# A change to a kernel

A Trainium2 kernel in Tile. Each change is traced through the code before it is run; then its result is given, and at the end why.

## The inputs

From the reference program:

~~~python
D_MODEL = 1024
BATCH = 1
SEQ = 2048
DEPTH = 1
N_META = 16
EPS = 1e-6
A_HEADS = 4
A_DK = 128
A_DV = 128
A_CONV = 4
A_CHUNK = 64
A_WK = A_HEADS * A_DK
A_WV = A_HEADS * A_DV
B_HEADS = 4
B_DK = 128
B_DV = 128
B_CHUNK = 16
B_WK = B_HEADS * B_DK
B_WV = B_HEADS * B_DV
PROJ_SPLITS = (A_WK, A_WK, A_WV, A_HEADS, A_HEADS, A_WV, B_WK, B_WK, B_WV, B_WV, D_MODEL, D_MODEL)
PROJ_WIDTH = sum(PROJ_SPLITS)
kernel_name = 'hybrid_gdn_hgrn2_gated_merge'
_first_inputs = setup_inputs
_narrow_inputs = setup_inputs
~~~

The reference program's inputs, by name, type and shape:

~~~text
x: float32 [1, 2048, 1024]
meta_tokens: float32 [16, 1024]
norm_w: float32 [1, 1024]
w_in: float32 [1, 1024, 6152]
conv_w: float32 [1, 4, 1536]
a_log: float32 [1, 4]
dt_bias: float32 [1, 4]
gnorm_a: float32 [1, 128]
gnorm_b: float32 [1, 128]
hgrn_lower_bounds: float32 [1, 512]
w_branch_a: float32 [1, 512, 1024]
w_branch_b: float32 [1, 512, 1024]
w_out: float32 [1, 1024, 1024]
final_norm_w: float32 [1024]
~~~

## The kernel

This version passes the check below. Parts that the changes do not touch are left out, as marked.

~~~python
from contextlib import ExitStack
from itertools import chain
import concourse.bass as bass
import concourse.tile as tile
from concourse import mybir
from concourse._compat import with_exitstack
F32 = mybir.dt.float32
F16 = mybir.dt.float16
U8 = mybir.dt.uint8
I32 = mybir.dt.int32
AF = mybir.ActivationFunctionType
ALU = mybir.AluOpType
AX = mybir.AxisListType
P = 128
D = 1024
KT = D // P
H = 4
NM = 16
TAPS = 4
EPS = 1e-6
XS = 1024.0
WS_EXP = 15
MS = 16384.0
TINY = 1e-30
YA, YB = 2.0 ** -20, 2.0 ** -19
OFS = 3000
AHEAD = 400
EARLY = 3
LV = 6
NTB = 1
YB_ = 3
HALF = (2, 6)
MOST = (0, 3, 6)
GATES = ("ga0", "ga1", "gb0", "gb1")
EVEN = (0, 2, 4, 6)
FIRST = (0, 1, 3, 4, 6)
DK = 128.0
OFF_Q, OFF_K, OFF_V, OFF_BA, OFF_Z = 0, 512, 1024, 1536, 1544
OFF_BQ, OFF_BF, OFF_BI, OFF_BG = 2056, 2568, 3080, 3592
OFF_GA, OFF_GB = 4104, 5128
LEVELS = [1, 2, 4, 8, 16, 32, 64]
C16 = {"ident": (0, 128), "gt": (128, 256), "le": (256, 384), "ones": (384, 512), "neg": (512, 1024)}
C32 = {"ident": (0, 128), "ones": (128, 256), "eye16": (256, 272), "nstrict": (272, 288),
       "lowb": (288, 320), "mA": (320, 321), "mB": (321, 322)}
@with_exitstack
def hybrid_kernel(ctx: ExitStack, tc: tile.TileContext, x, meta_tokens, norm_w, w_in, conv_w, a_log,
                  dt_bias, gnorm_a, gnorm_b, w_branch_a, w_branch_b, w_out, final_norm_w,
                  cst, out):
    nc = tc.nc
    V, A, G, T, SY = nc.vector, nc.scalar, nc.gpsimd, nc.tensor, nc.sync
    xf = x[0]
    of = out[0]
    seq = xf.shape[0]
    NCH = seq // P + 1
    NP_ = seq // (2 * P)
    NW = NCH * H
    cp = ctx.enter_context(tc.tile_pool(name="cp", bufs=1))
    wp = ctx.enter_context(tc.tile_pool(name="wp", bufs=6))
    sp = ctx.enter_context(tc.tile_pool(name="sp", bufs=3))
    tp = ctx.enter_context(tc.tile_pool(name="tp", bufs=2))
    xp = ctx.enter_context(tc.tile_pool(name="xp", bufs=2))
    ap = ctx.enter_context(tc.tile_pool(name="ap", bufs=1))
    ps = ctx.enter_context(tc.tile_pool(name="ps", bufs=2, space=bass.MemoryType.PSUM))
    dp = ctx.enter_context(tc.tile_pool(name="dp", bufs=1, space=bass.MemoryType.DRAM))
    k16 = cp.tile([P, 1024], F16, name="k16")
    k32 = cp.tile([P, 322], F32, name="k32")
    SY.dma_start(k32, cst[:, 1024 + 11 * 64:])
    def c16(n):
        a, b = C16[n]
        return k16[:, a:b]
    def c32(n):
        a, b = C32[n]
        return k32[:, a:b]
    A.preload_act_table_set("natural_log_exp_and_others")
    id32 = c32("ident")
    one = c32("ones")[:, 0:1]
    def psd(name="d"):
        return ps.tile([P, 512], F32, tag="d", name=name, bufs=3)
    def pse(name="e"):
        return ps.tile([P, 512], F32, tag="e", name=name, bufs=2)
    def pss(name="s"):
        return ps.tile([P, 512], F32, tag="s", name=name, bufs=2)
    def pso(name="o"):
        return ps.tile([P, 512], F32, tag="o", name=name, bufs=1)
    def raw_t(name, tag="raw"):
        return ap.tile([P, H, TAPS - 1 + 2 * P], F32, tag=tag, name=name, bufs=2 if tag == "raw" else 3)
    def acc_t(name):
        return raw_t(name, "acc").rearrange("p h i -> p (h i)")[:, :D]
    def rsqrt(dst, src, n, tag):
        t = tp.tile([P, n], F32, tag=f"rs{tag}", name=f"rs{tag}")
        V.tensor_scalar(dst.bitcast(I32), src.bitcast(I32), -0.5, float(0x5F3759DF), ALU.mult, ALU.add)
        for _ in range(3):
            V.tensor_tensor(t, dst, dst, ALU.mult)
            V.scalar_tensor_tensor(t, t, -0.5, src, ALU.mult, ALU.mult)
            V.scalar_tensor_tensor(dst, t, 1.5, dst, ALU.add, ALU.mult)
    def rows_to_cols(dst, src, n):
        st = tp.tile([n, P], F32, tag="r2c", name="r2c", bufs=1)
        SY.dma_start(st, src)
        pt = pss("r2cp")
        T.transpose(pt[:, :n], st, id32[:n, :n])
        V.tensor_copy(dst, pt[:, :n])
    nw = cp.tile([P, KT], F32, name="nw")
    rows_to_cols(nw, norm_w.rearrange("o (k p) -> (o k) p", p=P), KT)
    def load_small():
        cw = cp.tile([P, TAPS, 12], F32, name="cw")
        rows_to_cols(cw.rearrange("p j b -> p (j b)"), conv_w[0].rearrange("j (b p) -> (j b) p", p=P), TAPS * 12)
        gna = cp.tile([P, 1], F32, name="gna")
        gnb = cp.tile([P, 1], F32, name="gnb")
        SY.dma_start(gna, gnorm_a.rearrange("o p -> p o"))
        SY.dma_start(gnb, gnorm_b.rearrange("o p -> p o"))
        hv = cp.tile([1, 2, H], F32, name="hv")
        SY.dma_start(hv[:, 0, :], a_log)
        SY.dma_start(hv[:, 1, :], dt_bias)
        hb = cp.tile([P, 2, H], F32, name="hb")
        hbp = pss("hbp")
        T.matmul(hbp[:, :2 * H], c32("ones")[0:1, :], hv.rearrange("o a h -> o (a h)"), start=True, stop=True)
        V.tensor_copy(hb.rearrange("p a h -> p (a h)"), hbp[:, :2 * H])
        return cw, gna, gnb, hb
    def scale_of(stats, nt, tag):
        sc = cp.tile([P, 2], F32, name=f"sc_{tag}")
        s = sc[:, 0:1]
        np_ = psd("np")
        T.matmul(np_[:, 0:nt], c32("ones"), stats[:, :nt], start=True, stop=True)
        V.tensor_reduce(s, np_[:, 0:nt], AX.X, ALU.add)
        V.tensor_scalar(s.bitcast(I32), s.bitcast(I32), -0.5, float(0x5F3759DF + (WS_EXP << 23)), ALU.mult, ALU.add)
        V.tensor_scalar(s.bitcast(I32), s.bitcast(I32), 0x7F800000, None, ALU.bitwise_and)
        V.tensor_scalar(sc[:, 1:2], s, XS, None, ALU.mult)
        V.reciprocal(sc[:, 1:2], sc[:, 1:2])
        return sc
    def load_begin(parts, rows, tag, pool=None):
        w = (pool or wp).tile([P, KT, 2, 512], F16, tag="w", name=f"w_{tag}")
        raw = w.rearrange("p k a n -> p k (a n)").bitcast(F32)
        for (i0, src) in parts:
            SY.dma_start(raw[:, i0:i0 + 4, :], src)
        return w, raw, rows, tag
    def stats_steps(begun, dve=()):
        w, raw, rows, tag = begun
        stats = tp.tile([P, KT], F32, tag="stats", name="stats", bufs=4)
        for k in range(0, KT, 2):
            g = slice(k, k + 2)
            if k in dve:
                V.tensor_reduce(stats[:, g], raw[:, g, :], AX.X, ALU.max, apply_absolute_value=True)
                if rows is not None:
                    V.tensor_tensor(stats[:, g], stats[:, g], rows[:, g], ALU.mult)
                V.tensor_tensor(stats[:, g], stats[:, g], stats[:, g], ALU.mult)
            else:
                for j in (k, k + 1):
                    junk = sp.tile([P, 512], F16, tag="junk", name="junk", bufs=1)
                    sc = rows[:, j:j + 1] if rows is not None else 1.0
                    A.activation(junk, raw[:, j, :], AF.Square, scale=sc, accum_out=stats[:, j:j + 1])
            yield
        return w, raw, rows, tag, stats
    def split_steps(begun, dve=(), scale=None):
        E = scale or V
        w, raw, rows, tag, stats = begun
        sc = scale_of(stats, KT, tag)
        for k in range(KT):
            t = sp.tile([P, 512], F32, tag="st", name="wsc")
            if rows is not None:
                E.tensor_scalar(t, raw[:, k, :], rows[:, k:k + 1], sc[:, 0:1], ALU.mult, ALU.mult)
            else:
                V.tensor_scalar(t, raw[:, k, :], sc[:, 0:1], None, ALU.mult)
            A.activation(w[:, k, 0, :], t, AF.Copy)
            (V if k in dve else G).tensor_tensor(w[:, k, 1, :], t, w[:, k, 0, :], ALU.subtract)
            yield
        return w, sc[:, 1:2], sc[:, 0:1]
    def prepare(begun, dst, dve=((), ())):
        wsl[dst] = yield from split_steps((yield from stats_steps(begun, dve[0])), dve[1],
                                             G if dst in GATES else V)
        if dst in GATES:
            V.tensor_scalar(hu[:, GATES.index(dst):GATES.index(dst) + 1], wsl[dst][1], 0.5, None, ALU.mult)
    def run_steps(steps, n=None):
        for _ in (steps if n is None else range(n)):
            if n is not None and next(steps, steps) is steps:
                return
    def in_begin(off, tag, pool=None):
        ap = w_in[0][:, off:off + 512].rearrange("(k p) n -> p k n", p=P)
        return load_begin([(0, ap[:, 0:4, :]), (4, ap[:, 4:8, :])], nw, tag, pool)
    def br_begin(w, g, tag):
        ap = w[0].rearrange("(k p) n -> p k n", p=P)
        return load_begin([(0, ap[:, :, 0:512]), (4, ap[:, :, 512:1024])], g.broadcast_to([P, KT]), tag)
    def out_begin(i, pool):
        ap = w_out[0][:, i * 512:(i + 1) * 512].rearrange("(k p) n -> p k n", p=P)
        return load_begin([(0, ap[:, 0:4, :]), (4, ap[:, 4:8, :])], None, f"o{i}", pool)
    xs_d = [dp.tile([P, KT, 2, P if i == 0 else 2 * P], F16, name=f"xs_d{i}") for i in range(NP_ + 1)]
    ya_d = [dp.tile([P, H, 2, P], F16, name=f"ya_d{c}") for c in range(NCH)]
    yb_d = [dp.tile([P, H, 2, P], F16, name=f"yb_d{c}") for c in range(NCH)]
    uy = cp.tile([P, 2], F32, name="uy")
    ba = cp.tile([P, NCH, 2 * H], F32, name="ba")
    SPLITS = ((0, 0), (0, 1), (1, 0))
    def tok_major(po, xt, c0, wt, cols=512):
        for j in range(0, 512, cols):
            n = 0
            for k in range(KT):
                for (xa, wa) in SPLITS:
                    T.matmul(po[:, j:j + cols], xt[:, k, xa, c0:c0 + P], wt[:, k, wa, j:j + cols], start=(n == 0),
                             stop=(n == 23))
                    n += 1
    def ch_major(po, xt, c0, ncol, wt, h):
        n = 0
        for k in range(KT):
            for (xa, wa) in SPLITS:
                T.matmul(po, wt[:, k, wa, h * P:(h + 1) * P], xt[:, k, xa, c0:c0 + ncol],
                         start=(n == 0), stop=(n == 23))
                n += 1
    def heads(t):
        return t.rearrange("p (h i) -> p h i", h=H)
    cg = ExitStack()
    gp = cg.enter_context(tc.tile_pool(name="gp", bufs=1))
    wsl, beg = {}, {}
    hist = gp.tile([P, 3, H, TAPS - 1], F32, name="hist")
    G.memset(hist, 0.0)
    hu = cp.tile([P, 4], F32, name="hu")
    def conv(n, xt, pidx, dst, later=False, tag=None):
        nc_ = 1 if pidx == 0 else 2
        ntok = nc_ * P
        b = "qkv".index(n)
        raw = raw_t("raw", tag or ("raw" if n == "k" else "acc"))
        V.tensor_copy(raw[:, :, 0:TAPS - 1], hist[:, b])
        w = wsl[n][0]
        for g in range(2):
            pq = psd("pc")
            for j in range(2):
                if pidx == 0:
                    ch_major(pq[:, j * 256:j * 256 + NM], xt, P - NM, NM, w, 2 * g + j)
                else:
                    ch_major(pq[:, j * 256:(j + 1) * 256], xt, 0, 256, w, 2 * g + j)
            src = pq.rearrange("p (j i) -> p j i", j=2)
            if pidx == 0:
                A.activation(raw[:, 2 * g:2 * g + 2, TAPS - 1 + P - NM:TAPS - 1 + P], src[:, :, :NM], AF.Copy)
            else:
                with tc.high_priority(offset=OFS):
                    A.activation(raw[:, 2 * g:2 * g + 2, TAPS - 1:], src, AF.Copy)
        if pidx == 0:
            G.memset(raw[:, :, 0:TAPS - 1 + P - NM], 0.0)
        V.tensor_copy(hist[:, b], raw[:, :, ntok:ntok + TAPS - 1])
        def rows(h, j):
            return raw[:, h, j:j + ntok].rearrange("p (c i) -> p c i", c=nc_)
        for h in range(H):
            def wv(j):
                return cw[:, j, 4 * b + h:4 * b + h + 1]
            av = dst[:, h, 0:nc_]
            A.activation(av, rows(h, TAPS - 1), AF.Copy, scale=wv(TAPS - 1))
            for j in range(TAPS - 1):
                V.scalar_tensor_tensor(av, rows(h, j), wv(j), av, ALU.mult, ALU.add)
        def silu():
            th = raw[:, :, 0:ntok].rearrange("p h (c i) -> p h c i", c=nc_)
            for h in range(0, H, 2):
                A.activation(th[:, h:h + 2], dst[:, h:h + 2, 0:nc_], AF.Tanh, scale=0.5)
                V.scalar_tensor_tensor(dst[:, h:h + 2, 0:nc_], th[:, h:h + 2], 1.0, dst[:, h:h + 2, 0:nc_], ALU.add, ALU.mult)
        if later:
            return silu
        silu()
    def pair_tile(i):
        t = wp.tile([P, KT, 2, 512], F16, tag="w", name=f"pair{i}")
        t = t.rearrange("p k a n -> p (k a n)").bitcast(F32)
        kq = t[:, 0:2 * D].rearrange("p (h c a i) -> p h c a i", h=H, c=2, a=2)
        v = t[:, 2 * D:3 * D].rearrange("p (h c i) -> p h c i", h=H, c=2)
        lp = t[:, 3 * D:4 * D].rearrange("p (h a i) -> p h a i", h=H, a=2)
        return {"kq": kq, "k": kq[:, :, :, 0, :], "q": kq[:, :, :, 1, :], "v": v, "lp": lp}
    def xpair(p):
        t = xp.tile([P, KT, 2, 2 * P], F16, tag="x", name="x")
        SY.dma_start(t, xs_d[p + 1])
        return t
    def gate_tiles(c):
        if c % 3:
            t = raw_t("mix").rearrange("p h i -> p (h i)")[:, :D], acc_t("tb")
        else:
            t = mp.tile([P, 2, D], F32, tag="xm", name="gx")
            t = t[:, 0], t[:, 1]
        return [x.rearrange("p (a n) -> p a n", a=2) for x in t]
    def gate(c, xt, which, t, parts=(0, 1)):
        c0 = ((c - 1) % 2) * P
        for i in parts:
            n = f"g{which}{i}"
            j = 2 * "ab".index(which) + i
            pg = psd("pgate")
            tok_major(pg, xt, c0, wsl[n][0], 256 if c < 4 else 512)
            A.activation(t[:, i, :], pg, AF.Tanh, scale=hu[:, j:j + 1])
        return t
    bw = gp.tile([P, 2, KT, 2 * H], F16, name="bw")
    bst = gp.tile([P, KT, 2 * H], F32, name="bst")
    def load_ba():
        SY.dma_start(bst, w_in[0][:, OFF_BA:OFF_BA + 2 * H].rearrange("(k p) n -> p k n", p=P))
        stats = tp.tile([P, KT], F32, tag="stats", name="stats", bufs=4)
        sq = sp.tile([P, 512], F32, tag="st", name="sq")
        V.tensor_tensor(bst, bst, nw.unsqueeze(2).broadcast_to([P, KT, 2 * H]), ALU.mult)
        A.activation(sq[:, :KT * 2 * H], bst.rearrange("p k n -> p (k n)"), AF.Square, accum_out=stats[:, 0:1])
        sc = scale_of(stats, 1, "ba")
        A.activation(bw[:, 0], bst, AF.Copy, scale=sc[:, 0:1])
        V.scalar_tensor_tensor(bw[:, 1], bst, sc[:, 0:1], bw[:, 0], ALU.mult, ALU.subtract)
        return sc[:, 1:2]
    with ExitStack() as c1:
        p1 = c1.enter_context(tc.tile_pool(name="p1", bufs=1))
        p2 = c1.enter_context(tc.tile_pool(name="p1b", bufs=2))
        k8 = p1.tile([P, 11 * 64], U8, name="k8")
        Tbs = [p1.tile([P, 4 * 64, 4], F32, name=f"Tb{i}") for i in range(NTB)]
        S = p1.tile([P, H, P], F32, name="S_b")
        PTs = [p1.tile([P, H, P], F32, name=f"PT{i}") for i in range(2)]
        def xload(c):
            h = acc_t("hx")
            if c == 0:
                V.memset(h, 0.0)
                SY.dma_start(h[P - NM:P, :], meta_tokens)
            else:
                SY.dma_start(h, xf[(c - 1) * P:c * P, :])
            return h
        def xprep(h, xt, c0):
            ss = tp.tile([P, 1], F32, tag="ssx", name="ssx")
            junk = xt[:, 0:4, :, c0:c0 + P]
            A.activation(junk, h.rearrange("p (k a i) -> p k a i", k=4, a=2), AF.Square, accum_out=ss)
            ms = tp.tile([P, 1], F32, tag="msx", name="msx")
            V.tensor_scalar(ms, ss, 1.0 / D, EPS, ALU.mult, ALU.add)
            r = tp.tile([P, 1], F32, tag="rx", name="rx")
            rsqrt(r, ms, 1, "x")
            V.tensor_scalar(r, r, XS, None, ALU.mult)
            hs = [xt[:, :, a, c0:c0 + P] for a in range(2)]
            hk = h.rearrange("p (k i) -> p k i", k=KT)
            A.activation(hs[0], hk, AF.Copy, scale=r)
            V.scalar_tensor_tensor(hs[1], hk, r, hs[0], ALU.mult, ALU.subtract)
            for a in range(2):
                pt = ps.tile([P, KT, P], F16, tag="d", name="xT", bufs=3)
                for k in range(KT):
                    T.transpose(pt[:, k, :], hs[a][:, k, :], c16("ident"))
                with tc.high_priority(offset=OFS):
                    if a == 0:
                        A.activation(hs[a], pt, AF.Copy)
                    else:
                        V.tensor_copy(hs[a], pt)
        def ba_proj(c, xt, c0):
            pb = psd("pba")
            n = 0
            for k in range(KT):
                for (xa, wa) in SPLITS:
                    T.matmul(pb[:, :2 * H], xt[:, k, xa, c0:c0 + P], bw[:, wa, k, :], start=(n == 0), stop=(n == 23))
                    n += 1
            V.tensor_copy(ba[:, c, :], pb[:, :2 * H])
        def log1pexp(L, X):
            V.tensor_scalar(L.bitcast(I32), X.bitcast(I32), 0x7FFFFFFF, None, ALU.bitwise_and)
            A.activation(L, L, AF.Exp, scale=-1.0)
            A.activation(L, L, AF.Ln, bias=one)
        def project(xt, n, dst, L, j):
# ... lines 343 to 350 left out
            for g in range(2):
                X = dst[:, 2 * g:2 * g + 2, 0:n, 0:P]
                if n == 1:
                    G.memset(X[:, :, :, 0:P - NM], 0.0)
                    for h in range(2):
                        A.activation(X[:, h, 0, P - NM:], p4[2 * g + h][:, 0:NM], AF.Copy, scale=u)
                else:
                    pq = psd("pq")
                    for h in range(2):
# ... lines 360 to 362 left out
                L = p2.tile([P, 2, 2, P], F32, tag="L", name="L")[:, :, 0:n]
                log1pexp(L, X)
                yield g, X, L
        def query(xt):
            qx = p2.tile([P, H, 2, 3 * P // 2], F32, tag="qx", name="qx")
            for g, X, L in project(xt, 2, qx, "q", "bq"):
                mark["V"] = V.scalar_tensor_tensor(L, X, 0.0, L, ALU.min, ALU.subtract)
                mark["A"] = A.activation(L, L, AF.Exp)
                V.tensor_tensor(X, X, L, ALU.mult)
            return qx
        def front_f(xt, n):
            ff = p1.tile([P, H, 2, P], F32, tag="ff", name="ff")
            kk = raw_t("kk")[:, :, 0:2 * P].rearrange("p h (c i) -> p h c i", c=2)
            for g, X, L in project(xt, n, ff, "f", "bf"):
                kg = kk[:, 2 * g:2 * g + 2, 0:n]
                V.scalar_tensor_tensor(kg, X, 0.0, L, ALU.max, ALU.add)
                A.activation(kg, kg, AF.Exp, scale=-1.0)
                V.scalar_tensor_tensor(X, X, 0.0, L, ALU.min, ALU.subtract)
            return kk, ff
        def front_i(c, xt, c0):
            wi, ui = wsl["bi"][:2]
            v = p2.tile([P, H, P], F32, tag="v", name="v")
            pi = psd("pi")
            tok_major(pi, xt, c0, wi)
            with tc.high_priority(offset=OFS):
                A.activation(v, heads(pi), AF.Copy, scale=ui)
            return v
        def front_g(c, xt, c0):
            wg, ug = wsl["bg"][:2]
            sg = p2.tile([P, H, P], F32, tag="sg", name="sg")
            L = p2.tile([P, H, P], F32, tag="L", name="Lg")
            pg = psd("pg")
            tok_major(pg, xt, c0, wg)
            with tc.high_priority(offset=OFS):
                A.activation(sg, heads(pg), AF.Copy, scale=ug)
            log1pexp(L, sg)
            V.scalar_tensor_tensor(L, sg, 0.0, L, ALU.min, ALU.subtract)
            A.activation(L, L, AF.Exp)
            G.tensor_tensor(sg, sg, L, ALU.mult)
            return sg
        def decays(Tb, f):
            def row(s):
                a = 4 * (64 - P // s)
                return Tb[:, a:a + 4 * (P // (2 * s)) if s < P else a + 4]
            fv = f.rearrange("p h (n z t) -> p h n z t", z=2, t=2)
            V.tensor_tensor(row(2)[:, :, 1:3].rearrange("p (h n) z -> p h n z", h=H), fv[:, :, :, :, 0], fv[:, :, :, :, 1], ALU.add)
            for s in LEVELS[1:]:
                src = row(s)
                if s < 64:
                    sv = src.rearrange("p (n z) t -> p n z t", z=2)
                    a, b = sv[:, :, :, 1], sv[:, :, :, 2]
                else:
                    a, b = (src[:, :, j:j + 1].broadcast_to([P, H, 2]) for j in (1, 2))
                V.tensor_tensor(row(2 * s)[:, :, 1:3], a, b, ALU.add)
# ... lines 417 to 419 left out
        def lv_tile(name):
            return p1.tile([P, H, P], F32, tag="lv", name=name, bufs=LV)
        def blocks(t, s):
            return t.rearrange("p h (n z t) -> p (h n) z t", z=2, t=s)
        def scan1(c, kk, ff, qx, i, v, sg):
# ... lines 425 to 427 left out
            def pairs(t):
                return t.rearrange("p h (n t) -> p h n t", t=2)
            def times(K, s, a):
                n = lv_tile("lv")
                E = G if a == 2 else V
                E.tensor_tensor(blocks(n, s), blocks(K, s),
                                row(s)[:, :, a:a + 2].unsqueeze(3).broadcast_to([P, 2 * H * P // (4 * s), 2, s]), ALU.mult)
                return n
            K = lv_tile("K2")
            G.tensor_tensor(pairs(K)[:, :, :, 0], pairs(k)[:, :, :, 0], pairs(f)[:, :, :, 1], ALU.mult)
            A.activation(pairs(K)[:, :, :, 1], pairs(k)[:, :, :, 1], AF.Copy)
            if c > 0:
                PT = PTs[c % 2]
# ... lines 441 to 443 left out
                Q = lv_tile("Q2")
# ... lines 445 to 451 left out
                        T.matmul(plv[:, j], k[:, 2 * g + j], qx[:, 2 * g + j, i], start=True, stop=True)
                    V.copy_predicated(PT[:, hs], k8[:, 0:P].unsqueeze(1).broadcast_to([P, 2, P]), plv[:, :, 0:P])
                    V.copy_predicated(pairs(PT[:, hs])[:, :, :, 1], k8[:, P:P + 64].unsqueeze(1).broadcast_to([P, 2, 64]),
                                      plv[:, :, P:])
            for l, s in enumerate(LEVELS[1:]):
                if c > 0:
                    if s < 32:
                        pl = pse("pl")
                        for h in range(H):
                            T.matmul(pl[:, h * P:(h + 1) * P], K[:, h], Q[:, h], start=True, stop=True)
                        a = P + 64 + l * P
                        V.copy_predicated(PT, k8[:, a:a + P].unsqueeze(1).broadcast_to([P, H, P]), heads(pl))
                    else:
                        if s == 32:
                            plv = heads(pse("pl"))
                        for h in range(H):
                            for a in range(0, P, 2 * s):
                                T.matmul(plv[a:a + s, h, a + s:a + 2 * s], K[:, h, a:a + s], Q[:, h, a + s:a + 2 * s],
                                         start=True, stop=True)
                        for a in range(0, P, 2 * s):
                            A.activation(PT[a:a + s, :, a + s:a + 2 * s], plv[a:a + s, :, a + s:a + 2 * s], AF.Copy)
                    Q = times(Q, s, 0)
                K = times(K, s, 2)
            pk = pse("pk")
            for h in range(H):
                T.transpose(pk[:, h * P:(h + 1) * P], K[:, h, :], id32)
            kd = p1.tile([P, H, P], F32, tag="kd", name="kd")
            A.activation(kd, heads(pk), AF.Copy)
            if c > 0:
                po = pso("po")
                for h in range(H):
                    T.matmul(po[:, h * P:(h + 1) * P], Q[:, h, :], S[:, h, :], start=True, stop=False)
                    T.matmul(po[:, h * P:(h + 1) * P], PT[:, h, :], v[:, h, :], start=False, stop=True)
            pu = pss("pu")
            for h in range(H):
                T.matmul(pu[:, h * P:(h + 1) * P], kd[:, h, :], v[:, h, :], start=True, stop=True)
            if c == 0:
                V.tensor_copy(S, heads(pu))
                return
            for h in range(H):
                V.scalar_tensor_tensor(S[:, h, :], S[:, h, :], row(P)[:, h, 1:2], pu[:, h * P:(h + 1) * P], ALU.mult, ALU.add)
            ss = tp.tile([P, H], F32, tag="ssb", name="ssb")
            for h in range(H):
                A.activation(kd[:, h, :], po[:, h * P:(h + 1) * P], AF.Square, accum_out=ss[:, h:h + 1])
            V.tensor_scalar(ss, ss, 1.0 / (DK * DK), EPS, ALU.mult, ALU.add)
            r = tp.tile([P, H], F32, tag="rb", name="rb")
            rsqrt(r, ss, H, "b")
            V.tensor_scalar(r, r, uy[:, 1:2], None, ALU.mult)
            finish(c, heads(po), r, sg, sg, yb_d, p1, "o")
        def finish(c, po, r, sg, y, y_d, pool, psx):
            for h in range(H):
                V.scalar_tensor_tensor(y[:, h, :], po[:, h, :], r[:, h:h + 1], sg[:, h, :], ALU.mult, ALU.mult)
            yp = pool.tile([P, 2, H, P], F16, tag="yp", name="yp", bufs=1)
            A.activation(yp[:, 0], y, AF.Copy)
            G.tensor_tensor(yp[:, 1], y, yp[:, 0], ALU.subtract)
            pt = ps.tile([P, H, 2, P], F16, tag=psx, name="yT", bufs=1 if psx == "o" else 2)
            for a in range(2):
                for h in range(H):
                    T.transpose(pt[:, h, a, :], yp[:, a, h, :], c16("ident"))
            yt = pool.tile([P, H, 2, P], F16, tag="yt", name="yt", bufs=1)
            A.activation(yt, pt, AF.Copy)
            SY.dma_start(y_d[c], yt)
        xt = xp.tile([P, KT, 2, 2 * P], F16, tag="x", name="x0")
        xnext = xp.tile([P, KT, 2, 2 * P], F16, tag="x", name="x")
        h0 = xload(0)
        mark = {}
        def begin(n, off):
            beg[n] = in_begin(off, n)
        def ready_slice(n, most=MOST):
            run_steps(prepare(beg[n], n, (HALF, most)))
        begin("bf", OFF_BF)
        for i, dst in enumerate((k16, k8)):
            n = dst.shape[1]
            t = raw_t("kst").rearrange("p h i -> p (h i)")
            SY.dma_start(t[:, :n], cst[:, 1024 * i:1024 * i + n])
            G.tensor_scalar(dst, t[:, :n], 1.0, 0.0, ALU.mult, ALU.add)
        for t in PTs + Tbs:
            G.memset(t, 0.0)
        for t in Tbs:
            G.memset(t[:, :, 0:4:3], 1.0)
        h1 = xload(1)
        begin("bq", OFF_BQ)
        h2 = xload(2)
        xprep(h0, xt, 0)
        begin("bi", OFF_BI)
        begin("bg", OFF_BG)
        ready_slice("bf", FIRST)
        SY.dma_start(xs_d[0], xt[:, :, :, 0:P])
        f0 = front_f(xt, 1)
        xprep(h1, xnext, 0)
        xprep(h2, xnext, P)
        f1 = front_f(xnext, 2)
        ready_slice("bq")
        qx = query(xnext)
        ready_slice("bi")
        prev = (0, *f0, None, 0, front_i(0, xt, 0), None)
        x0 = xt
        for p in range(NP_):
            xt = xnext
            c = 2 * p + 1
            for i in range(2):
                scan1(*prev)
                if i == 0:
                    if p > 0:
                        f1 = front_f(xt, 2)
                        qx = query(xt)
                    SY.dma_start(xs_d[p + 1], xt)
                if p == 0 and i == 0:
                    ready_slice("bg")
                    V.tensor_scalar(uy[:, 1:2], wsl["bg"][2], YB * XS, DK ** -0.5, ALU.mult, ALU.mult)
                got = front_i(c + i, xt, i * P), front_g(c + i, xt, i * P)
                if p == 0 and i == 0:
                    uba = load_ba()
                    cw, gna, gnb, hb = load_small()
                    ba_proj(0, x0, 0)
                prev = (c + i, *f1, qx, i, *got)
                ba_proj(c + i, xt, i * P)
                if p < NP_ - 1:
                    if i == 0:
                        xnext = xp.tile([P, KT, 2, 2 * P], F16, tag="x", name="x")
                    xprep(xload(c + 2 + i), xnext, i * P)
                if p > 0:
                    with tc.issue_after(mark["A"].ins), tc.issue_after(mark["V"].ins):
                        run_steps(bg, 2)
            if p == 0:
                beg["k"] = in_begin(OFF_K, "ak")
                beg["v"] = in_begin(OFF_V, "av")
                bg = chain(prepare(beg["k"], "k"), prepare(beg["v"], "v"))
        scan1(*prev)
        run_steps(bg)
        x0 = xp.tile([P, KT, 2, 2 * P], F16, tag="x", name="x")
        SY.dma_start(x0[:, :, :, 0:P], xs_d[0])
        xt = xpair(0)
        prs = [pair_tile(0)]
        beg["q"] = in_begin(OFF_Q, "aq")
        def taps(n):
            b = "qkv".index(n)
            V.tensor_scalar(cw[:, :, 4 * b:4 * b + 4], cw[:, :, 4 * b:4 * b + 4], wsl[n][1], None, ALU.mult)
        ends = []
        for n in "kv":
            taps(n)
            ends.append(conv(n, x0, 0, prs[0][n], True, "acc"))
        prs.append(pair_tile(1))
        ends.append(conv("k", xt, 1, prs[1]["k"], True))
        V.tensor_scalar(uy[:, 1:2], wsl["bg"][1], XS / YB, None, ALU.mult)
        bav = ba.rearrange("p c (a h) -> p a c h", a=2)
        lg = gp.tile([P, 2, NCH, H], F32, name="lg")
        V.tensor_scalar(lg, bav, uba, None, ALU.mult)
        V.tensor_tensor(lg[:, 1], lg[:, 1], hb[:, 1, :].unsqueeze(1).broadcast_to([P, NCH, H]), ALU.add)
        V.tensor_scalar(lg[:, 0], lg[:, 0], -1.0, None, ALU.mult)
        sft = gp.tile([P, 2, NCH, H], F32, name="sft")
        V.tensor_scalar(sft.bitcast(I32), lg.bitcast(I32), 0x7FFFFFFF, None, ALU.bitwise_and)
        A.activation(sft, sft, AF.Exp, scale=-1.0)
        last_ln = A.activation(sft, sft, AF.Ln, bias=one)
        V.scalar_tensor_tensor(sft, lg, 0.0, sft, ALU.max, ALU.add)
        beta = gp.tile([P, NCH, H], F32, name="beta")
        A.activation(beta, sft[:, 0], AF.Exp, scale=-1.0)
        A.activation(hb[:, 0, :], hb[:, 0, :], AF.Exp)
        V.scalar_tensor_tensor(lg[:, 1], sft[:, 1], -1.0, hb[:, 0, :].unsqueeze(1).broadcast_to([P, NCH, H]),
                               ALU.mult, ALU.mult)
        gv = lg[:, 1]
        gh = gp.tile([P, 2, NCH, H], F16, name="gh")
        V.tensor_scalar(gh[:, 0], gv, -60000.0, None, ALU.max)
        V.scalar_tensor_tensor(gh[:, 1], gv, -60000.0, gh[:, 0], ALU.max, ALU.subtract)
        g32 = gp.tile([P, 2, NCH, H], F32, name="g32")
        V.tensor_copy(g32, gh)
        eG = gp.tile([P, NCH, H], F32, name="eG")
        eR = gp.tile([P, NCH, H], F32, name="eR")
        eL = gp.tile([P, NCH, H], F32, name="eL")
        for dst, msk in ((eG, "le"), (eR, "gt"), (eL, "ones")):
            pg = psd("pg3")
            for a in range(2):
                T.matmul(pg[:, :NW], c16(msk), gh[:, a].rearrange("p c h -> p (c h)"), start=(a == 0), stop=(a == 1))
            A.activation(dst.rearrange("p c h -> p (c h)"), pg[:, :NW], AF.Exp)
        with tc.issue_after(last_ln.ins):
            for e in ends:
                e()
        conv("v", xt, 1, prs[1]["v"])
        run_steps(prepare(beg["q"], "q", ((), EVEN)))
        beg["z"] = in_begin(OFF_Z, "az")
        taps("q")
        conv("q", x0, 0, prs[0]["q"])
        conv("q", xt, 1, prs[1]["q"])
        run_steps(prepare(beg["z"], "z", ((), EVEN)))
    mp = cg.enter_context(tc.tile_pool(name="mp", bufs=1))
    def branch(c, y_d, w, t):
        y = mp.tile([P, H, 2, P], F16, tag="y", name="y", bufs=YB_)
        SY.dma_start(y, y_d[c])
        for i in range(2):
            pb = pse("pbr")
            n = 0
            for h in range(H):
                for (xa, wa) in SPLITS:
                    T.matmul(pb, y[:, h, xa, :], w[0][:, 4 * i + h, wa, :], start=(n == 0), stop=(n == 11))
                    n += 1
            V.scalar_tensor_tensor(t[:, i, :], t[:, i, :], 1.0, pb, ALU.add, ALU.mult)
    with ExitStack() as c2:
        p1 = c2.enter_context(tc.tile_pool(name="q1", bufs=1))
        p2 = c2.enter_context(tc.tile_pool(name="q2", bufs=2))
        S = p1.tile([P, H, P], F32, name="S_a")
        G.memset(S, 0.0)
        XTs = [p1.tile([P, H, P], F32, name=f"XT{i}") for i in range(2)]
        X64s = [p1.tile([64, H, 64], F32, name=f"X64{i}") for i in range(2)]
        for t in XTs + X64s:
            G.memset(t, 0.0)
        def prep(c, pr, i):
            kq, vt_src = pr["kq"][:, :, i], pr["v"][:, :, i]
            LP = pr["lp"] if i == 0 else p1.tile([P, H, 2, P], F32, tag="LP", name="LP")
            pk = pse("pkt")
            for h in range(H):
                T.transpose(pk[:, h * P:(h + 1) * P], kq[:, h, 0, :], id32)
            ssq = tp.tile([P, 2, H], F32, tag="ssq", name="ssq")
            kt = p1.tile([P, H, P], F32, tag="kt", name="kt", bufs=3)
            for h in range(H):
                A.activation(kt[:, h, :], pk[:, h * P:(h + 1) * P], AF.Square, accum_out=ssq[:, 0, h:h + 1])
            A.activation(kt, heads(pk), AF.Copy)
            if c > 0:
                pq = pse("pqt")
                for h in range(H):
                    T.transpose(pq[:, h * P:(h + 1) * P], kq[:, h, 1, :], id32)
                for h in range(H):
                    A.activation(LP[:, h, 0, :], pq[:, h * P:(h + 1) * P], AF.Square, accum_out=ssq[:, 1, h:h + 1])
            else:
                V.tensor_copy(ssq[:, 1], ssq[:, 0])
            V.tensor_scalar(ssq, ssq, 4.0 * EPS, None, ALU.add)
            rr = tp.tile([P, 3, H], F32, tag="rr", name="rr", bufs=4)
            rsqrt(rr[:, 0:2].rearrange("p a h -> p (a h)"), ssq.rearrange("p a h -> p (a h)"), 2 * H, "k")
            sb2 = tp.tile([P, H], F32, tag="sb2", name="sb2")
            V.scalar_tensor_tensor(sb2, ssq[:, 0], 0.5, rr[:, 0], ALU.mult, ALU.mult)
            V.tensor_tensor(rr[:, 0], rr[:, 0], rr[:, 0], ALU.mult)
            V.tensor_tensor(rr[:, 0], rr[:, 0], beta[:, c, :], ALU.mult)
            V.tensor_scalar(rr[:, 1], rr[:, 1], DK ** -0.5, None, ALU.mult)
            V.tensor_tensor(rr[:, 2], rr[:, 0], eR[:, c, :], ALU.mult)
            pv = pse("pvt")
            for h in range(H):
                T.transpose(pv[:, h * P:(h + 1) * P], vt_src[:, h], id32)
            vt = p1.tile([P, H, P], F32, tag="vt", name="vt", bufs=2)
            for h in range(H):
                A.activation(vt[:, h, :], pv[:, h * P:(h + 1) * P], AF.Copy, scale=sb2[:, h:h + 1])
            gm = p1.tile([P, 2, H, P], F16, tag="gd", name="gm")
            for a in range(2):
                for h in range(H):
                    G.tensor_scalar(gm[:, a, h, :], c16("le"), g32[:, a, c, h:h + 1], 0.0, ALU.mult, ALU.add)
            pe = pse("pdec")
            T.matmul(pe, c16("ident"), c16("neg"), start=True, stop=False)
            for a in range(2):
                T.matmul(pe, c16("gt"), gm[:, a].rearrange("p h i -> p (h i)"), start=False, stop=(a == 1))
            dec = p1.tile([P, H, P], F32, tag="gd", name="dec")
            A.activation(dec, heads(pe), AF.Exp)
            for g in range(2):
                pl = pse("pkq")
                for j in range(2):
                    h = 2 * g + j
                    T.matmul(pl[:, j * 256:(j + 1) * 256], kq[:, h, 0, :], kq[:, h].rearrange("p a i -> p (a i)"),
                             start=True, stop=True)
                for j in range(2):
                    h = 2 * g + j
                    V.scalar_tensor_tensor(LP[:, h], pl[:, j * 256:(j + 1) * 256].rearrange("p (a i) -> p a i", a=2),
                                           rr[:, 0, h:h + 1], dec[:, h, :].unsqueeze(1).broadcast_to([P, 2, P]),
                                           ALU.mult, ALU.mult)
            return kt, vt, LP, rr
        def inverse(LPs, XT_, X64_):
            n = len(LPs) * H
            Uc = p1.tile([P, H, 32], F32, tag="Uc", name="Uc")
            for i, LP in enumerate(LPs):
                for b in range(4):
                    q = slice(32 * b, 32 * b + 32)
                    A.activation(Uc[q, i * H:(i + 1) * H, :], LP[q, :, 0, q], AF.Copy)
            Uc = Uc[:, :n]
            U = p1.tile([P, H, 16], F32, tag="U16", name="U16")[:, :n]
            R = p1.tile([P, H, 16], F32, tag="R16", name="R16")[:, :n]
            Y = p1.tile([P, H, 16], F32, tag="Y16", name="Y16")[:, :n]
            V.tensor_scalar(U, Uc[:, :, 0:16], c32("mA"), None, ALU.mult)
            V.scalar_tensor_tensor(U, Uc[:, :, 16:32], c32("mB"), U, ALU.mult, ALU.add)
            V.tensor_tensor(U, U, c32("nstrict").unsqueeze(1).broadcast_to([P, n, 16]), ALU.mult)
            V.tensor_copy(Y, c32("eye16").unsqueeze(1).broadcast_to([P, n, 16]))
            hv_ = [slice(0, n // 2), slice(n // 2, n)]
            for c in range(15, 0, -1):
                for e in hv_:
                    V.stream_shuffle(R[:, e, c:], Y[:, e, c:], [c] * 16 + [16 + c] * 16)
                for e in hv_:
                    V.tensor_tensor(R[:, e, c:], R[:, e, c:], U[:, e, c:c + 1].broadcast_to([P, n // 2, 16 - c]), ALU.mult)
                for e in hv_:
                    V.tensor_tensor(Y[:, e, c:], Y[:, e, c:], R[:, e, c:], ALU.add)
            Mt = p1.tile([P, H, 32], F32, tag="Mt", name="Mt")[:, :n]
            V.tensor_tensor(Mt, Uc, c32("lowb").unsqueeze(1).broadcast_to([P, n, 32]), ALU.mult)
            CT = p1.tile([P, H, 32], F32, tag="CT", name="CT")[:, :n]
            C = p1.tile([P, H, 32], F32, tag="CC", name="CC")[:, :n]
            V.tensor_scalar(CT[:, :, 0:16], Y, c32("mA"), None, ALU.mult)
            V.tensor_scalar(CT[:, :, 16:32], Y, c32("mB"), None, ALU.mult)
            V.transpose(C.rearrange("p h i -> p (h i)"), CT.rearrange("p h i -> p (h i)"))
            py = pso("py")
            pyv = py.rearrange("p (h i) -> p h i", i=32)
            for e in range(n):
# ... lines 746 to 748 left out
            Y1 = p1.tile([P, H, 32], F32, tag="Y1", name="Y1")[:, :n]
# ... lines 750 to 758 left out
            for i, (LP, XT, X64) in enumerate(zip(LPs, XT_, X64_)):
# ... lines 760 to 767 left out
                Y2 = p1.tile([P, H, 32], F32, tag="Y2", name="Y2")
# ... lines 769 to 791 left out
                Y3 = p1.tile([P, H, 64], F32, tag="Y3", name="Y3")
# ... lines 793 to 799 left out
        def zgate(xt, c0):
            pz = psd("pzg")
            tok_major(pz, xt, c0, wsl["z"][0], 256)
            uz = tp.tile([P, 1], F32, tag="uz", name="uz")
            V.tensor_scalar(uz, wsl["z"][1], 0.5, None, ALU.mult)
            zs = p2.tile([P, H, P], F32, tag="zs", name="zs")
            A.activation(zs, heads(pz), AF.Tanh, scale=uz)
            V.scalar_tensor_tensor(zs, zs, 1.0, heads(pz), ALU.add, ALU.mult)
            return zs
        def scan2(c, kq, kt, vt, LP, rr, XT, zs):
            w = p1.tile([P, H, P], F32, tag="wy", name="w2")
            if c == 0:
                V.tensor_copy(w, vt)
            else:
# ... lines 814 to 819 left out
                ne = tp.tile([P, H], F32, tag="ne", name="ne")
# ... lines 821 to 824 left out
                o = p1.tile([P, H, P], F32, tag="o2", name="o2")
# ... lines 826 to 830 left out
            yd = p1.tile([P, H, P], F32, tag="wy", name="yd")
# ... lines 832 to 842 left out
            ys = p1.tile([P, H, P], F32, tag="yy", name="ys")
# ... lines 844 to 848 left out
            ss = tp.tile([P, H], F32, tag="ssa", name="ssa")
            y = p1.tile([P, H, P], F32, tag="yy", name="y")
# ... lines 851 to 856 left out
            r = tp.tile([P, H], F32, tag="ra", name="ra")
# ... lines 858 to 860 left out
        def stage(c, pr, i):
            kt, vt, LP, rr = prep(c, pr, i)
            XT = XTs[c % 2]
            inverse([LP], [XT], X64s[c % 2:c % 2 + 1])
            return (c, pr["kq"][:, :, i], kt, vt, LP, rr, XT)
        def gate_begin(n):
            beg[n] = in_begin((OFF_GA if n[1] == "a" else OFF_GB) + 512 * int(n[2]), n)
            return prepare(beg[n], n)
        def xpair_mid(p):
            if p % 3 != 2:
                return xpair(p)
            t = mp.tile([P, KT, 2, 2 * P], F16, tag="xm", name="xm")
            SY.dma_start(t, xs_d[p + 1])
            return t
        prev = stage(0, prs[0], 0) + (None,)
        for p in range(NP_):
            pr, pn = prs[(p + 1) % 2], prs[p % 2]
            for i in range(2):
                c = 2 * p + 1 + i
# ... lines 880 to 883 left out
                prev = prev + (zs,)
                if p < NP_ - 1:
                    if i == 0:
                        xn = xpair_mid(p + 1)
                        conv("k", xn, p + 2, pn["k"])
                        conv("q", xn, p + 2, pn["q"])
                        if p == NP_ - 2:
                            bg = chain(gate_begin("ga0"), gate_begin("ga1"))
                    else:
                        conv("v", xn, p + 2, pn["v"])
                        if p == NP_ - 2:
                            run_steps(bg, 13)
                            bg2 = gate_begin("gb0")
                elif i == 0:
                    run_steps(bg)
                    gt = {j: gate_tiles(j) for j in (1, 2, 3)}
                    xg = {1: xpair(0)}
                    xg[2] = xg[1]
                    gate(1, xg[1], "a", gt[1][0])
                else:
                    bg3 = gate_begin("gb1")
                    run_steps(bg2)
                    xg[3] = xg[4] = xpair(1)
                    gate(2, xg[2], "a", gt[2][0])
                    beg["bra"] = br_begin(w_branch_a, gna, "bra")
                    run_steps(bg3)
                    for j in (1, 2):
                        gate(j, xg[j], "b", gt[j][1], (0,))
# ... lines 912 to 915 left out
            xt = xn
        beg["brb"] = br_begin(w_branch_b, gnb, "brb")
        ready = [(j, *gt[j]) for j in (1, 2, 3)]
        with tc.high_priority(offset=AHEAD):
            scan2(*prev)
        run_steps(prepare(beg["bra"], "bra", ((), EVEN)))
        for c in range(1, EARLY + 1):
            branch(c, ya_d, wsl["bra"], gt[c][0])
        V.tensor_scalar(uy[:, 0:1], wsl["z"][1], 0.5 * XS / YA, None, ALU.mult)
    with ExitStack() as c3:
        p1 = c3.enter_context(tc.tile_pool(name="r1", bufs=1))
        p2 = c3.enter_context(tc.tile_pool(name="r2", bufs=2))
        wx = c3.enter_context(tc.tile_pool(name="wx", bufs=2))
        fnw = p1.tile([P, D], F32, name="fnw")
        SY.dma_start(fnw, final_norm_w.rearrange("(o d) -> o d", o=1).broadcast_to([P, D]))
        def gates(c):
            if c % 2 == 1:
                xg[c] = xg[c + 1] = xpair((c - 1) // 2)
            t = gate_tiles(c)
            for w in range(2):
                gate(c, xg[c], "ab"[w], t[w])
            return c, *t
        beg["o0"], beg["o1"] = out_begin(0, wx), out_begin(1, wx)
        run_steps(prepare(beg["brb"], "brb", ((), EVEN)))
        wba, wbb = wsl["bra"], wsl["brb"]
        run_steps(prepare(beg["o0"], "o0", (HALF, EVEN)))
        run_steps(prepare(beg["o1"], "o1", (HALF, EVEN)))
        wo = [wsl["o0"], wsl["o1"]]
        us = p1.tile([P, 4], F32, name="us")
# ... lines 945 to 949 left out
        def merge(c, mix, tb):
            if c > EARLY:
                branch(c, ya_d, wba, mix)
            h = acc_t("hres").rearrange("p (a n) -> p a n", a=2)
            SY.dma_start(h, xf[(c - 1) * P:c * P, :].rearrange("t (a n) -> t a n", a=2))
            branch(c, yb_d, wbb, tb)
            V.tensor_scalar(mix, mix, fA, None, ALU.mult)
            V.scalar_tensor_tensor(mix, tb, fB, mix, ALU.mult, ALU.add)
            mm = tp.tile([P, 4], F32, tag="mm", name="mm")
# ... lines 959 to 963 left out
            ms = p1.tile([P, 2, KT, P], F16, tag="ms", name="ms")
# ... lines 965 to 967 left out
            mt = p1.tile([P, 2, KT, P], F16, tag="mt", name="mt")
            for a in range(2):
                pt = ps.tile([P, KT, P], F16, tag="s", name="mT")
                for k in range(KT):
                    T.transpose(pt[:, k, :], ms[:, a, k, :], c16("ident"))
                if a == 0:
                    A.activation(mt[:, a], pt, AF.Copy)
                else:
                    V.tensor_copy(mt[:, a], pt)
            ss = tp.tile([P, 1], F32, tag="ssf", name="ssf")
# ... lines 978 to 987 left out
            r = tp.tile([P, 1], F32, tag="rf", name="rf")
            rsqrt(r, ss, 1, "f")
            hf = h.rearrange("p a n -> p (a n)")
            V.scalar_tensor_tensor(hf, hf, r, fnw, ALU.mult, ALU.mult)
            SY.dma_start(of[(c - 1) * P:c * P, :], hf)
        for c in range(1, NCH):
            merge(*ready.pop(0))
            if c + 3 < NCH:
                ready.append(gates(c + 3))
    cg.close()
def _constants():
# ... lines 999 to 1024 left out
_INS = ["x", "meta_tokens", "norm_w", "w_in", "conv_w", "a_log", "dt_bias", "gnorm_a", "gnorm_b",
        "w_branch_a", "w_branch_b", "w_out", "final_norm_w"]
def kernel(**inputs):
# ... lines 1028 to 1036 left out
    for name, a in given.items():
        arrays[f"in_{name}_dram"] = a
        args.append(nc.dram_tensor(f"in_{name}_dram", a.shape, _mybir.dt.from_np(a.dtype), kind="ExternalInput").ap())
    o = nc.dram_tensor("out_0_dram", given["x"].shape, _mybir.dt.float32, kind="ExternalOutput").ap()
# ... lines 1041 to 1045 left out
~~~

## The check

Each version is built for the chip and then run in the instruction-level simulator with its race detector on. The run must end, and the outputs must be finite and agree with the reference within bounds. A version can fail by a data race, a semaphore race, a deadlock, NaN or inf, wrong values, a read of memory that it has not written, or a refusal by the build. The simulator fills memory that was never written with NaN and refuses most reads of bytes that still belong to an earlier tile. Tile gives a tile its slot at its first write; tiles of one tag take their slots in the order in which the code first writes them, while other ready work may be reordered; a deadlock over slots is found when the kernel is built.

## Change 1, to the kernel above

~~~diff
--- before.py
+++ after.py
@@ -27,6 +27,8 @@
 AHEAD = 400
 EARLY = 3
 LV = 6
+LAST = (2, 8)
+MID = 4
 NTB = 1
 YB_ = 3
 HALF = (2, 6)
@@ -559,31 +561,39 @@
                 if p == 0 and i == 0:
                     ready_slice("bg")
                     V.tensor_scalar(uy[:, 1:2], wsl["bg"][2], YB * XS, DK ** -0.5, ALU.mult, ALU.mult)
-                got = front_i(c + i, xt, i * P), front_g(c + i, xt, i * P)
                 if p == 0 and i == 0:
                     uba = load_ba()
                     cw, gna, gnb, hb = load_small()
                     ba_proj(0, x0, 0)
+                last = p == NP_ - 1
+                if i == 0 or not last:
+                    got = front_i(c + i, xt, i * P), front_g(c + i, xt, i * P)
+                    ba_proj(c + i, xt, i * P)
+                else:
+                    got = got2
+                if i == 0 and last:
+                    got2 = front_i(c + 1, xt, P), front_g(c + 1, xt, P)
+                    ba_proj(c + 1, xt, P)
+                    prs = [pair_tile(0), pair_tile(1)]
+                    beg["q"] = in_begin(OFF_Q, "aq")
+                    beg["z"] = in_begin(OFF_Z, "az")
+                    bg = chain(bg, prepare(beg["q"], "q"), prepare(beg["z"], "z"))
+                    x0 = xp.tile([P, KT, 2, 2 * P], F16, tag="x", name="x")
+                    SY.dma_start(x0[:, :, :, 0:P], xs_d[0])
                 prev = (c + i, *f1, qx, i, *got)
-                ba_proj(c + i, xt, i * P)
                 if p < NP_ - 1:
                     if i == 0:
                         xnext = xp.tile([P, KT, 2, 2 * P], F16, tag="x", name="x")
                     xprep(xload(c + 2 + i), xnext, i * P)
                 if p > 0:
                     with tc.issue_after(mark["A"].ins), tc.issue_after(mark["V"].ins):
-                        run_steps(bg, 2)
+                        run_steps(bg, LAST[i] if last else 2)
             if p == 0:
                 beg["k"] = in_begin(OFF_K, "ak")
                 beg["v"] = in_begin(OFF_V, "av")
                 bg = chain(prepare(beg["k"], "k"), prepare(beg["v"], "v"))
         scan1(*prev)
-        run_steps(bg)
-        x0 = xp.tile([P, KT, 2, 2 * P], F16, tag="x", name="x")
-        SY.dma_start(x0[:, :, :, 0:P], xs_d[0])
         xt = xpair(0)
-        prs = [pair_tile(0)]
-        beg["q"] = in_begin(OFF_Q, "aq")
         def taps(n):
             b = "qkv".index(n)
             V.tensor_scalar(cw[:, :, 4 * b:4 * b + 4], cw[:, :, 4 * b:4 * b + 4], wsl[n][1], None, ALU.mult)
@@ -591,7 +601,6 @@
         for n in "kv":
             taps(n)
             ends.append(conv(n, x0, 0, prs[0][n], True, "acc"))
-        prs.append(pair_tile(1))
         ends.append(conv("k", xt, 1, prs[1]["k"], True))
         V.tensor_scalar(uy[:, 1:2], wsl["bg"][1], XS / YB, None, ALU.mult)
         bav = ba.rearrange("p c (a h) -> p a c h", a=2)
@@ -627,12 +636,11 @@
             for e in ends:
                 e()
         conv("v", xt, 1, prs[1]["v"])
-        run_steps(prepare(beg["q"], "q", ((), EVEN)))
-        beg["z"] = in_begin(OFF_Z, "az")
+        run_steps(bg, MID)
         taps("q")
         conv("q", x0, 0, prs[0]["q"])
         conv("q", xt, 1, prs[1]["q"])
-        run_steps(prepare(beg["z"], "z", ((), EVEN)))
+        run_steps(bg)
     mp = cg.enter_context(tc.tile_pool(name="mp", bufs=1))
     def branch(c, y_d, w, t):
         y = mp.tile([P, H, 2, P], F16, tag="y", name="y", bufs=YB_)
~~~

### Trace

1. Hunks in order.
- Constants `LAST = (2, 8)`, `MID = 4`: step counts for `run_steps`.
- Loop: `got` moves behind `load_ba`, `load_small`, `ba_proj(0, ...)`. At p=7, i=0 chunk 16's `front_i`, `front_g`, `ba_proj` are traced early (tags `v`, `sg`, `L`, PSUM `d`, buffer `ba`). Both pair tiles and the `q`, `z` loads (tag `w`), the new `bg` chain and the `x0` reload (tag `x`) move there too.
- After the loop: `run_steps(bg)`, the `x0` load, `prs` and `beg["q"]` are removed.
- `prs.append(pair_tile(1))` is removed.
- The two `prepare` runs for `q`, `z` become `run_steps(bg, MID)` and `run_steps(bg)`, with the default `dve=((), ())`.

2. Sizes: seq = 2048, NCH = 17, NP_ = 8, p = 0..7, c = 2p+1, so `last` holds at c = 15.

3. Are `wsl["k"]`, `wsl["v"]`, `wsl["q"]`, `wsl["z"]` set before their reads? One `prepare` yields 4 times in `stats_steps` and 8 times in `split_steps`, 12 in all. `wsl[dst] = yield from ...` assigns only on the call after yield 12.
- p = 1..6 give 6×2×2 = 24 calls. Calls 1–12 are k; call 13 assigns `wsl["k"]` and runs v1; call 24 is v12.
- p=7, i=0: the chain is extended, then 2 calls. Call 25 assigns `wsl["v"]`, exhausts the inner chain and runs q1; call 26 is q2.
- p=7, i=1: 8 calls, q3..q10.
- `taps("k")`, `taps("v")` follow the loop, after calls 13 and 25, so the removed `run_steps(bg)` had nothing left to give them.
- `MID` = 4: q11, q12, then assignment of `wsl["q"]` with z1, then z2. `taps("q")` comes next and finds the entry, with all 8 k-slices split.
- `run_steps(bg)` with `n=None` drains z and assigns `wsl["z"]` before `zgate`.
The comment-free `run_steps(bg, 13)` for the gates in the passing code agrees with 12 yields plus one.

4. Tag `w`, `bufs=6`. Through the loop six tiles are live: bf, bq, bi, bg, ak, av. The order of first writes for the four new ones is q (DMA), z (DMA), pair0 (`conv("k", x0, 0, ...)`), pair1 (`conv("k", xt, 1, ...)`). Does any wait for a slot whose last reader is traced later?
- bf and bq are used by `front_f(xt, 2)` and `query(xt)` at p=7, i=0, ahead of `in_begin(OFF_Q, ...)`. The lines of `project` that read them are partly left out; its only printed callers are these two.
- bi and bg are last read by `got2 = front_i(c + 1, xt, P), front_g(c + 1, xt, P)`. At i=1 the branch is `got = got2`, with no further projection.
- The later `wsl["bg"][1]` is `sc[:, 1:2]` in pool `cp`, not the `w` tile.
Four slots free up before the four tiles need them, leaving ak, av, aq, az, pair0, pair1: six of six.

5. Tags `v` and `sg`, pool `p2`, `bufs=2`. At p=7, i=0 `scan1(*prev)` for chunk 14 is traced first and holds the last reads of v14 (`pu` matmuls) and sg14 (`finish(c, heads(po), r, sg, sg, ...)`). v15 takes the slot of v13; v16 waits for v14, whose readers precede it. v15 is read by `scan1` at i=1, v16 by the `scan1(*prev)` after the loop. At most two are live, and the same count holds for `sg`. `Lg` is written and read inside `front_g`.

6. Tag `x`, `bufs=2`. At p=6 `xnext` becomes pair 7's tile. Pair 6's tile is last read at p=6, i=1 by `front_g` and `ba_proj`, so the new `x0` takes its slot. Its source `xs_d[0]` was written by `SY.dma_start(xs_d[0], xt[:, :, :, 0:P])` before the loop, and Tile tracks that DRAM tile's read after write. `xpair(0)` then needs pair 7's slot; its readers (`got`, `got2`, both `ba_proj`, the `xs_d[8]` store) are all at p=7, i=0. No `xprep` runs at p=7, by `if p < NP_ - 1`.

7. Does the rebound name `x0` reach a wrong reader? `ba_proj(0, x0, 0)` runs at p=0 only, on the original tile. `conv(n, x0, 0, ...)` reads `xt[:, k, xa, c0:c0 + ncol]` with c0 = 112, ncol = 16, columns 112..127, inside the loaded 0..127.

8. Coverage of `ba`, read whole by `V.tensor_scalar(lg, bav, uba, ...)`. Row 0 at p=0; rows 1..14 at p=0..6; row 15 from `ba_proj(c + i, xt, 0)` and row 16 from `ba_proj(c + 1, xt, P)`. All 17 rows are written. `bw` comes from `load_ba()`, traced before the first `ba_proj`. At i=1, `prev = (16, *f1, qx, 1, *got2)` pairs chunk 16 with column offset P, as before.

9. The reorder at p=0, i=0. `front_g(1)` needs `wsl["bg"]`, set by `ready_slice("bg")` just above. `load_ba` and `load_small` take `stats`, `st`, `r2c`, PSUM `d` and `s` tiles that are written and read within those calls, so none is held across `front_i`.

10. `issue_after(mark["A"].ins)` and `mark["V"]` at p=7. The marks are in the last group of `query` at p=7, i=0. The gated steps q1..q10 need the q load, which waits on a slot freed by `front_f` or `query` matmuls. Those matmuls precede the marks and need nothing from q. The `psd("np")` tile of `scale_of` at q5 depends on q1..q4 only. Every edge points to an earlier instruction, so no cycle forms.

11. Engines. With `dve[1] = ()` every `tensor_tensor(w[:, k, 1, :], t, w[:, k, 0, :], ALU.subtract)` for q and z goes to `G`. `t` (pool `sp`) and `w` (pool `wp`) are SBUF, so the rule of the Trainium skill, "PSUM — Partial Sum Buffer", that GpSimd cannot touch PSUM is respected. Each slice k is copied to `t` before its bytes are overwritten, also across the pause between q10 and q11, since slices 6 and 7 stay raw until their own steps. Consecutive GpSimd instructions work on different slices and partitions map one to one.

12. Interleaving with the conv phase. The q and z steps use Square and Copy between Exp, Ln and Tanh; the Trainium skill, "ScalarE: Activation LUTs", states that the compiler back end puts a load before every activation that needs one. The order of `hist` updates per b (pidx 0, then 1) is unchanged. `prs` keeps index 0 and 1 for `stage(0, prs[0], 0)` and the second loop. No new tag or size is added, so space is the same, and the removed blocks carried no manual waits.

13. Weighing. The step counts reach every `wsl` assignment before its read, all slot waits point backwards in trace order, and every moved read has its writer. The riskiest new access is the pair of loads into tag `w` at p=7, i=0 while six tiles are live; `got2 = front_i(c + 1, xt, P), front_g(c + 1, xt, P)` with `got = got2` closes it by ending the use of bi and bg there. The remaining risk is a slot deadlock at build through left-out lines of `project` or `scan1`. The version is expected to pass.

Verdict before the run: it passes the check (chance of passing: 88 in 100).

### Result

The version passed the check.

## Why change 1 passed

A near version read memory that it had not written, or went out of bounds:

~~~text
RuntimeError: Attempt to read data for sbuf tensor bw_139 (id: 14) accessed memory that's uninitialized
~~~

From that version to this one:

~~~diff
--- before.py
+++ after.py
@@ -28,4 +28,6 @@
 EARLY = 3
 LV = 6
+LAST = (2, 8)
+MID = 4
 NTB = 1
 YB_ = 3
@@ -560,4 +562,8 @@
                     ready_slice("bg")
                     V.tensor_scalar(uy[:, 1:2], wsl["bg"][2], YB * XS, DK ** -0.5, ALU.mult, ALU.mult)
+                if p == 0 and i == 0:
+                    uba = load_ba()
+                    cw, gna, gnb, hb = load_small()
+                    ba_proj(0, x0, 0)
                 last = p == NP_ - 1
                 if i == 0 or not last:
@@ -575,8 +581,4 @@
                     x0 = xp.tile([P, KT, 2, 2 * P], F16, tag="x", name="x")
                     SY.dma_start(x0[:, :, :, 0:P], xs_d[0])
-                if p == 0 and i == 0:
-                    uba = load_ba()
-                    cw, gna, gnb, hb = load_small()
-                    ba_proj(0, x0, 0)
                 prev = (c + i, *f1, qx, i, *got)
                 if p < NP_ - 1:
@@ -586,5 +588,5 @@
                 if p > 0:
                     with tc.issue_after(mark["A"].ins), tc.issue_after(mark["V"].ins):
-                        run_steps(bg, 2)
+                        run_steps(bg, LAST[i] if last else 2)
             if p == 0:
                 beg["k"] = in_begin(OFF_K, "ak")
@@ -592,5 +594,4 @@
                 bg = chain(prepare(beg["k"], "k"), prepare(beg["v"], "v"))
         scan1(*prev)
-        run_steps(bg, 3)
         xt = xpair(0)
         def taps(n):
@@ -636,5 +637,5 @@
                 e()
         conv("v", xt, 1, prs[1]["v"])
-        run_steps(bg, 13)
+        run_steps(bg, MID)
         taps("q")
         conv("q", x0, 0, prs[0]["q"])
~~~

The change lifts `ba_proj(c + i, xt, i * P)` up beside `front_i` and `front_g`. That call's matmuls read `bw[:, wa, k, :]`. The only writers of `bw` are in `load_ba()`: `A.activation(bw[:, 0], bst, ...)` and `V.scalar_tensor_tensor(bw[:, 1], ...)`. In the original kernel the call stood below the `if p == 0 and i == 0:` block holding `uba = load_ba()`, and that position protected it. This version moves the block above `last = p == NP_ - 1`, so `bw` is written before `ba_proj(0, x0, 0)` and `ba_proj(1, xt, 0)`.

The near version left the block below the lifted call. At p = 0, i = 0 the projection of chunk 1 was traced before any write of `bw`. The message, "bw_139 ... accessed memory that's uninitialized", names the tile but not the reader; the matmuls of that call are the only reads of `bw` traced ahead of its first write. The deciding rule comes from the code order and the message: a read traced ahead of a tile's first write has no write to wait for. On a chip, row 1 of `ba` would come from stale bytes (not run).

The other risk is tag `w`, with six of six slots taken. `got = got2` ends the reads of bi and bg at p = 7, i = 0, where the new loads are traced.

The trace in hindsight. Step 8 decided it: "`bw` comes from `load_ba()`, traced before the first `ba_proj`". The counts in step 3 hold (24 calls, q1..q10, then q11, q12, z1, z2).

Four steps carry false words, all harmless. Step 6, pair 7's readers "are all at p=7, i=0": `xprep` also reads that tile at p = 6, and the list omits `front_f` and `query`. Step 9, "written and read within those calls": `sq` (tag `st`) is written and never read. Step 10, "depends on q1..q4 only": the `np` tile also needs one of the three `d` slots. Step 13, `got2` "closes it": the two loads need two slots, and by step 4 bf and bq give those up without `got2`.

Step 13 ranked the `w` loads riskiest, while the near version broke at `bw`. Steps 4 and 5 rested partly on left-out lines of `project` and `scan1`, and step 10 guessed which slot q takes. The finished build settles the doubt about a slot deadlock.

To carry over. When a call is lifted inside a loop whose first trip holds one-time setup such as `load_ba()`, list every tile the call reads and confirm that on that first trip the writer is still traced before it.
